# Reordering the start-up phase (conditioning load, PE warm-up, weight preparation, sum of squares) and rebuilding the gate-row broadcast and pooling schedule of the hybrid mixer kernel

A Trainium2 kernel in Tile, reviewed for correctness before it was run.

## The reference

~~~python
import jax, jax.numpy as jnp
from jax import lax
import numpy as np
D_MODEL = 1024
BATCH = 1
SEQ = 1024
DEPTH = 1
CTX_LEN = 256
GRID_W = 64
W_LRU = 1024
LRU_HEADS = 16
LRU_HEAD_DIM = W_LRU // LRU_HEADS
CONV_W = 4
LRU_C = 8.0
W_FFT = 512
FFT_GROUPS = 4
FFT_GROUP_DIM = W_FFT // FFT_GROUPS
W_POOL = 512
POOL_WINDOWS = (2, 4, 8, 16)
POOL_GROUPS = len(POOL_WINDOWS)
POOL_GROUP_DIM = W_POOL // POOL_GROUPS
N_BRANCH = 3
IN_COLS = 2 * W_LRU + 2 * W_FFT + 2 * W_POOL + N_BRANCH * D_MODEL
SPLIT_POINTS = tuple(int(v) for v in np.cumsum([W_LRU, W_LRU, W_FFT, W_FFT, W_POOL, W_POOL]))
RMS_EPS = 1e-6
POS_BASE = 10000.0
kernel_name = "hybrid_rglru_fourier_pool_dit"
def rms_norm(x, g):
    xf = x.astype(jnp.float32)
    y = xf * lax.rsqrt(jnp.mean(xf * xf, axis=-1, keepdims=True) + RMS_EPS)
    return (y * g.astype(jnp.float32)).astype(x.dtype)
def sincos_2d(n_tokens, d, dtype):
    rows = n_tokens // GRID_W
    gr, gc = jnp.meshgrid(jnp.arange(rows), jnp.arange(GRID_W), indexing="ij")
    quarter = d // 4
    omega = 1.0 / (POS_BASE ** (jnp.arange(quarter, dtype=jnp.float32) / quarter))
    def emb(p):
        ang = p.reshape(-1).astype(jnp.float32)[:, None] * omega[None, :]
        return jnp.concatenate([jnp.sin(ang), jnp.cos(ang)], axis=-1)
    return jnp.concatenate([emb(gr), emb(gc)], axis=-1).astype(dtype)
def in_split(h, w_in):
    z = h @ w_in
    u_lru, z_lru, u_fft, z_fft, u_pool, z_pool, gate_logits = jnp.split(z, SPLIT_POINTS, axis=-1)
    return u_lru, z_lru, u_fft, z_fft, u_pool, z_pool, gate_logits
def depthwise_conv(u, w, b):
    pad = CONV_W // 2
    out = lax.conv_general_dilated(
        u, w[:, None, :], window_strides=(1,), padding=[(pad, CONV_W - 1 - pad)],
        dimension_numbers=("NWC", "WIO", "NWC"), feature_group_count=u.shape[-1])
    return out + b
def block_diag(u, w, b):
    bsz, t, _ = u.shape
    uh = u.reshape(bsz, t, LRU_HEADS, LRU_HEAD_DIM)
    return jnp.einsum("bthi,hij->bthj", uh, w).reshape(bsz, t, W_LRU) + b
def lru_coeffs(xc, wa, ba, wx, bx, lam):
    r = jax.nn.sigmoid(block_diag(xc, wa, ba)).astype(jnp.float32)
    i = jax.nn.sigmoid(block_diag(xc, wx, bx)).astype(jnp.float32)
    log_a = -LRU_C * r * jax.nn.softplus(-lam.astype(jnp.float32))
    a = jnp.exp(log_a)
    b = jnp.sqrt(-jnp.expm1(2.0 * log_a)) * (i * xc.astype(jnp.float32))
    return a, b
def linear_scan(a, b, h0):
    def combine(lft, rgt):
        return lft[0] * rgt[0], rgt[0] * lft[1] + rgt[1]
    acc_a, acc_h = lax.associative_scan(combine, (a, b), axis=1)
    return acc_h + acc_a * h0[:, None, :]
def lru_direction(xc_ctx, xc_lat, wa, ba, wx, bx, lam, reverse):
    flip = (lambda t: jnp.flip(t, axis=1)) if reverse else (lambda t: t)
    a_c, b_c = lru_coeffs(flip(xc_ctx), wa, ba, wx, bx, lam)
    h_c = linear_scan(a_c, b_c, jnp.zeros((xc_ctx.shape[0], W_LRU), jnp.float32))
    a_l, b_l = lru_coeffs(flip(xc_lat), wa, ba, wx, bx, lam)
    h_l = linear_scan(a_l, b_l, h_c[:, -1])
    return flip(h_c), flip(h_l)
def fourier_mix(u, w):
    bsz, t, _ = u.shape
    ug = u.reshape(bsz, t, FFT_GROUPS, FFT_GROUP_DIM).astype(jnp.float32)
    f = jnp.fft.fft2(ug, axes=(1, 3), norm="ortho").real.astype(u.dtype)
    return jnp.einsum("btgi,gij->btgj", f, w).reshape(bsz, t, W_FFT)
def pool_mix(u, w, scale):
    bsz, t, _ = u.shape
    uf = u.astype(jnp.float32)
    cs = jnp.concatenate([jnp.zeros_like(uf[:, :1]), jnp.cumsum(uf, axis=1)], axis=1)
    pos = jnp.arange(t)
    parts = []
    for g, win in enumerate(POOL_WINDOWS):
        sl = slice(g * POOL_GROUP_DIM, (g + 1) * POOL_GROUP_DIM)
        lo = jnp.clip(pos - win // 2, 0, t)
        hi = jnp.clip(pos + win - win // 2, 0, t)
        csg = cs[..., sl]
        cnt = (hi - lo).astype(jnp.float32)[None, :, None]
        mean = (jnp.take(csg, hi, axis=1) - jnp.take(csg, lo, axis=1)) / cnt
        parts.append(mean - uf[..., sl])
    p = jnp.concatenate(parts, axis=-1).astype(u.dtype).reshape(bsz, t, POOL_GROUPS, POOL_GROUP_DIM)
    y = jnp.einsum("btgi,gij->btgj", p, w).reshape(bsz, t, W_POOL)
    return y * scale
def branch_merge(y_lru, z_lru, y_fft, z_fft, y_pool, z_pool, gate_logits, proj_a, proj_b, proj_c, w_out):
    ya = (y_lru * jax.nn.silu(z_lru)) @ proj_a
    yb = (y_fft * jax.nn.silu(z_fft)) @ proj_b
    yc = (y_pool * jax.nn.silu(z_pool)) @ proj_c
    g = jax.nn.sigmoid(gate_logits.reshape(gate_logits.shape[:-1] + (N_BRANCH, D_MODEL)))
    m = g[..., 0, :] * ya + g[..., 1, :] * yb + g[..., 2, :] * yc
    return m @ w_out
def setup_inputs(seed: int = 0) -> dict:
    key = jax.random.key(seed)
    ks = jax.random.split(key, 24)
    f32 = jnp.float32
    nrm = lambda k, shape, s: jax.random.normal(k, shape, f32) * s
    u = jax.random.uniform(ks[14], (DEPTH, 2, W_LRU), f32, minval=0.9, maxval=0.999)
    s = u ** (1.0 / LRU_C)
    lam = jnp.log(s) - jnp.log1p(-s)
    return {
        "x": nrm(ks[0], (BATCH, SEQ, D_MODEL), 1.0),
        "c": nrm(ks[1], (BATCH, D_MODEL), 1.0),
        "ctx": nrm(ks[2], (BATCH, CTX_LEN, D_MODEL), 1.0),
        "c_ctx": nrm(ks[3], (D_MODEL,), 1.0),
        "norm_g": 1.0 + nrm(ks[4], (DEPTH, D_MODEL), 0.02),
        "ada_w": nrm(ks[5], (DEPTH, D_MODEL, 3 * D_MODEL), 0.5 * D_MODEL ** -0.5),
        "ada_b": nrm(ks[6], (DEPTH, 3 * D_MODEL), 0.01),
        "w_in": nrm(ks[7], (DEPTH, D_MODEL, IN_COLS), D_MODEL ** -0.5),
        "conv_w": nrm(ks[8], (DEPTH, CONV_W, W_LRU), CONV_W ** -0.5),
        "conv_b": nrm(ks[9], (DEPTH, W_LRU), 0.01),
        "lru_wa": nrm(ks[10], (DEPTH, 2, LRU_HEADS, LRU_HEAD_DIM, LRU_HEAD_DIM), LRU_HEAD_DIM ** -0.5),
        "lru_ba": nrm(ks[11], (DEPTH, 2, W_LRU), 0.01),
        "lru_wx": nrm(ks[12], (DEPTH, 2, LRU_HEADS, LRU_HEAD_DIM, LRU_HEAD_DIM), LRU_HEAD_DIM ** -0.5),
        "lru_bx": nrm(ks[13], (DEPTH, 2, W_LRU), 0.01),
        "lru_lam": lam,
        "fft_w": nrm(ks[15], (DEPTH, FFT_GROUPS, FFT_GROUP_DIM, FFT_GROUP_DIM), FFT_GROUP_DIM ** -0.5),
        "pool_w": nrm(ks[16], (DEPTH, POOL_GROUPS, POOL_GROUP_DIM, POOL_GROUP_DIM), POOL_GROUP_DIM ** -0.5),
        "pool_scale": 1.0 + nrm(ks[17], (DEPTH, W_POOL), 0.02),
        "proj_a": nrm(ks[18], (DEPTH, W_LRU, D_MODEL), W_LRU ** -0.5),
        "proj_b": nrm(ks[19], (DEPTH, W_FFT, D_MODEL), W_FFT ** -0.5),
        "proj_c": nrm(ks[20], (DEPTH, W_POOL, D_MODEL), W_POOL ** -0.5),
        "w_out": nrm(ks[21], (DEPTH, D_MODEL, D_MODEL), D_MODEL ** -0.5),
        "final_g": 1.0 + nrm(ks[22], (D_MODEL,), 0.02),
    }
def reference(x, c, ctx, c_ctx, norm_g, ada_w, ada_b, w_in, conv_w, conv_b, lru_wa, lru_ba, lru_wx, lru_bx,
              lru_lam, fft_w, pool_w, pool_scale, proj_a, proj_b, proj_c, w_out, final_g):
    n_lat = x.shape[1]
    x = x + sincos_2d(n_lat, x.shape[-1], x.dtype)[None]
    for l in range(DEPTH):
        last = l == DEPTH - 1
        mod_lat = jax.nn.silu(c) @ ada_w[l] + ada_b[l]
        mod_ctx = jax.nn.silu(c_ctx) @ ada_w[l] + ada_b[l]
        sh_l, sc_l, gt_l = jnp.split(mod_lat, 3, axis=-1)
        sh_c, sc_c, gt_c = jnp.split(mod_ctx, 3, axis=-1)
        h_lat = rms_norm(x, norm_g[l]) * (1.0 + sc_l[:, None]) + sh_l[:, None]
        h_ctx = rms_norm(ctx, norm_g[l]) * (1.0 + sc_c) + sh_c
        ul_lru, zl_lru, ul_fft, zl_fft, ul_pool, zl_pool, gl = in_split(h_lat, w_in[l])
        uc_lru, zc_lru, uc_fft, zc_fft, uc_pool, zc_pool, gc = in_split(h_ctx, w_in[l])
        xc_lat = depthwise_conv(ul_lru, conv_w[l], conv_b[l])
        xc_ctx = depthwise_conv(uc_lru, conv_w[l], conv_b[l])
        hc_f, hl_f = lru_direction(xc_ctx, xc_lat, lru_wa[l, 0], lru_ba[l, 0], lru_wx[l, 0], lru_bx[l, 0],
                                   lru_lam[l, 0], False)
        hc_b, hl_b = lru_direction(xc_ctx, xc_lat, lru_wa[l, 1], lru_ba[l, 1], lru_wx[l, 1], lru_bx[l, 1],
                                   lru_lam[l, 1], True)
        y_lru_lat = (hl_f + hl_b).astype(x.dtype)
        out_lat = branch_merge(y_lru_lat, zl_lru, fourier_mix(ul_fft, fft_w[l]), zl_fft,
                               pool_mix(ul_pool, pool_w[l], pool_scale[l]), zl_pool, gl,
                               proj_a[l], proj_b[l], proj_c[l], w_out[l])
        if not last:
            y_lru_ctx = (hc_f + hc_b).astype(ctx.dtype)
            out_ctx = branch_merge(y_lru_ctx, zc_lru, fourier_mix(uc_fft, fft_w[l]), zc_fft,
                                   pool_mix(uc_pool, pool_w[l], pool_scale[l]), zc_pool, gc,
                                   proj_a[l], proj_b[l], proj_c[l], w_out[l])
            ctx = ctx + gt_c * out_ctx
        x = x + gt_l[:, None] * out_lat
    return rms_norm(x, final_g)
_first_inputs = setup_inputs
def setup_inputs(seed=0):
    import zlib
    import numpy as np
    out = dict(_first_inputs(seed))
    spreads = {}
    factors = {'ctx': 5.111,
     'norm_g': 4.188,
     'ada_b': 2.833,
     'conv_b': 6.999,
     'lru_ba': 8.0,
     'lru_bx': 8.0,
     'pool_scale': 8.0,
     'final_g': 2.867}
    for name, (base, spread) in spreads.items():
        noise = np.random.default_rng([zlib.crc32(name.encode()), seed]).standard_normal(out[name].shape)
        drawn = base * np.exp(spread * noise) if base else spread * noise
        out[name] = __import__('jax').numpy.asarray(drawn.astype(out[name].dtype))
    for name, factor in factors.items():
        out[name] = (out[name] * factor).astype(out[name].dtype)
    return out
_narrow_inputs = setup_inputs
def setup_inputs(seed=0):
    out = dict(_narrow_inputs(seed))
    wider = {'c_ctx': 3.81, 'lru_ba': 12.0, 'lru_bx': 10.01, 'pool_scale': 4.55, 'final_g': 3.22}
    for name, times in wider.items():
        mean = out[name].mean()
        out[name] = (mean + times * (out[name] - mean)).astype(out[name].dtype)
    return out
_drawn_inputs = setup_inputs
def setup_inputs(seed=0):
    import zlib
    import numpy as np
    out = dict(_drawn_inputs(seed))
    spreads = {}
    factors = {}
    for name, (base, spread) in spreads.items():
        noise = np.random.default_rng([zlib.crc32(name.encode()), seed]).standard_normal(out[name].shape)
        drawn = base * np.exp(spread * noise) if base else spread * noise
        out[name] = __import__('jax').numpy.asarray(drawn.astype(out[name].dtype))
    for name, factor in factors.items():
        out[name] = (out[name] * factor).astype(out[name].dtype)
    return out
~~~

## The kernel before

This version passed the check below.

Parts that the change does not touch are left out, as marked.

~~~python
from contextlib import ExitStack
import concourse.bass as bass
import concourse.tile as tile
from concourse import mybir
from concourse._compat import with_exitstack
F32 = mybir.dt.float32
F32R = mybir.dt.float32r
AF = mybir.ActivationFunctionType
ALU = mybir.AluOpType
D = 1024
T = 1024
TC = 256
NK = 8
HALF = 512
EPS = 1e-6
WINS = (2, 4, 8, 16)
O_NG, O_AB, O_CW, O_CB, O_BA, O_BX, O_LAM, O_PS = 0, 8, 32, 64, 72, 88, 104, 120
N_SMALL = 124
B_ULRU, B_ZLRU, B_UF, B_ZF, B_UP, B_ZP, B_G = 0, 8, 16, 20, 24, 28, 32
@with_exitstack
def tile_hybrid_mixer(
    ctx: ExitStack,
# ... lines 23 to 45 left out
):
    nc = tc.nc
    V, S, G, PE, SP = nc.vector, nc.scalar, nc.gpsimd, nc.tensor, nc.sync
    const = ctx.enter_context(tc.tile_pool(name="const", bufs=1))
    p4 = ctx.enter_context(tc.tile_pool(name="p4", bufs=36))
    praw = ctx.enter_context(tc.tile_pool(name="praw", bufs=3))
    pwt = ctx.enter_context(tc.tile_pool(name="pw", bufs=6))
    p2 = ctx.enter_context(tc.tile_pool(name="p2", bufs=10))
    p1 = ctx.enter_context(tc.tile_pool(name="p1", bufs=3))
    pacc = ctx.enter_context(tc.tile_pool(name="pacc", bufs=4, space=bass.MemoryType.PSUM))
    pd = ctx.enter_context(tc.tile_pool(name="pd", bufs=1, space=bass.MemoryType.DRAM))
    def f4(name, shape=(128, 1024), pool=None):
        return (pool or p4).tile(list(shape), F32, tag="t4", name=name)
    def f2(name, shape=(128, 512)):
        return p2.tile(list(shape), F32, tag="t2", name=name)
    def r4(name, shape=(128, 1024), pool=None):
        return (pool or p4).tile(list(shape), F32R, tag="t4", name=name)
    def r2(name, shape=(128, 512)):
        return p2.tile(list(shape), F32R, tag="t2", name=name)
    def acc(name):
        return pacc.tile([128, 1024], F32, tag="acc", name=name)
    kept = {}
    stores, late = [], 0
    def keep(key, t, part=slice(0, 1024)):
        if key not in kept:
            kept[key] = pd.tile([128, 1024], F32, tag="k_" + key, name="k_" + key)
# ... lines 72 to 104 left out
    class Weight:
        def __init__(self, name, src, shape=(128, NK, 128), pools=(praw, pwt, pwt)):
            self.name, self.shape, self.pools = name, shape, pools
            self.raw = f4(name + "_f", shape, pools[0])
            SP.dma_start(out=self.raw, in_=src)
        def mk(self):
            self.hi, self.lo = (r4(self.name + n, self.shape, p) for n, p in zip(("_h", "_l"), self.pools[1:]))
            return self.hi
        def low(self, eng):
            eng.tensor_tensor(self.lo, self.raw, f(self.hi), op=ALU.subtract)
            self.raw = None
        def ready(self, eng="act", low="dve"):
            if self.raw is not None:
                self.mk()
                split(self.hi, self.lo, self.raw, eng, low)
                self.raw = None
            return self
    class Queue:
        AHEAD = 2
        def __init__(self, items):
            self.items, self.made, self.pos = items, [], 0
        def load(self, n):
            while len(self.made) < min(n, len(self.items)):
# ... lines 128 to 136 left out
        def take(self, key, eng="act", ahead=1, low="dve"):
            assert self.items[self.pos][0] == key, (key, self.items[self.pos][0])
            self.load(self.pos + 1 + max(self.AHEAD, ahead))
            w = self.made[self.pos][1].ready(eng, low)
            for n in range(ahead):
                if self.pos + 1 + n < len(self.made):
                    self.made[self.pos + 1 + n][1].ready(eng, low)
            self.made[self.pos] = (key, None)
            self.pos += 1
            return w
    def mm3(o, pairs, first=True, last=True):
        n = len(pairs)
        for i, (wh, wl, xh, xl) in enumerate(pairs):
            PE.matmul(out=o, lhsT=wl, rhs=xh, start=first and i == 0, stop=False)
            PE.matmul(out=o, lhsT=wh, rhs=xl, start=False, stop=False)
            PE.matmul(out=o, lhsT=wh, rhs=xh, start=False, stop=last and i == n - 1)
    sml = const.tile([128, N_SMALL], F32, name="sml")
    pos = const.tile([128, 320], F32, name="pos")
    ones = const.tile([128, 128], F32, name="ones")
    edge = const.tile([128, 26], F32, name="edge")
    eps = const.tile([128, 1], F32, name="eps")
    sc = const.tile([128, 160], F32, name="sc")
    b1 = sc[:, 0:8]
    gsc, shc = ([[const.tile([128, 1], F32, name=f"{n}{v}_{k}") for k in range(NK)] for v in range(2)]
                for n in ("gsc", "shc"))
    gtc = sc[:, 40:48]
    c8 = sc[:, 48:64]
    c4 = sc[:, 64:80]
    tmp = [sc[:, 80 + 16 * i:96 + 16 * i] for i in range(4)]
    rss = sc[:, 144:160]
    ht = {}
    ch = [None] * 2
    cl = [None] * 2
    def hs(k, h):
        return tuple(t[:, h * HALF:(h + 1) * HALF] for t in ht[k])
# ... lines 172 to 176 left out
    KK = (128, NK, 128)
# ... lines 178 to 184 left out
    ET = mybir.EngineType
    REST = {ET.DVE, ET.Activation, ET.Pool, ET.SP}
    with tc.manual_schedule(engines={ET.PE}):
# ... lines 188 to 196 left out
        warm = p2.tile([128, 512], F32, tag="t2", name="warm")
        G.memset(warm, 0.5)
        G.memset(ones, 1.0)
        act(rss[:, 0:1], eps, AF.Silu)
        xt = [f4(f"x{k}") for k in range(NK)]
        sb = [f4("sb0"), None]
        ada_t, wt, cx = {}, {}, []
        H = [slice(0, HALF), slice(HALF, T)]
        def load_ada(n):
            ada_t[n] = f4(f"ada{n}")
            SP.dma_start(out=ada_t[n], in_=ada[n])
        FIRST, NEXT, LAST = ("z0", "z1", "z2", "z3"), ("z4", "z5"), ("z6", "z7")
        chunks = []
        def load_chunk(c):
            chunks.append(Weight(f"wc{c}", w_in[B_ZLRU:B_ZLRU + 4, :, 2 * c:2 * c + 2, :].rearrange("b p k o -> p b k o"),
                                 (128, 4, 2, 128), CHUNK_POOLS[c]))
        CHUNK_POOLS = ((praw, pwt, pwt),) * 3 + ((praw, p4, p4),)
        def load_w(nm):
            wt[nm] = Weight("w" + nm, item(nm)[1], KK, (praw, p4, p4))
        crow = f4("crow", (1, 1024))
        SP.dma_start(out=crow, in_=cc[0:1, :])
        SP.dma_start(out=pos, in_=k_pos)
        for k in range(NK):
            SP.dma_start(out=xt[k], in_=xT[k])
            if k == 0:
                SP.dma_start(out=sml, in_=small)
            load_ada(8 + k)
            if k in (0, 2, 4):
                load_chunk(k // 2)
        SP.dma_start(out=edge, in_=k_edge)
        def add_pos(k, eng=V):
            v = xt[k].rearrange("p (r c) -> p r c", c=64)
            if k < 4:
                e = pos[:, k * 16:(k + 1) * 16].unsqueeze(2).to_broadcast([128, 16, 64])
            else:
                e = pos[:, 64 + (k - 4) * 64:64 + (k - 3) * 64].unsqueeze(1).to_broadcast([128, 16, 64])
            eng.tensor_tensor(v, v, e, op=ALU.add)
        rstd = f4("rstd")
        junk = p2.tile([128, 1024], mybir.dt.bfloat16, tag="t2", name="junk")
        bz = p1.tile([128, 8], F32, tag="t1", name="bz")
        pre_ps = acc("warm")
        def warm_up(n):
            for _ in range(n):
                PE.matmul(out=pre_ps[:, 0:512], lhsT=warm[:, 0:128], rhs=warm, start=True, stop=True)
        def rstd_part(vs, pss):
            for v, ps in zip(vs, pss):
                act(v, ps, AF.Ln, scale=1.0 / D, bias=eps)
            for v in vs:
                act(v, v, AF.Exp, scale=-0.5)
        def dot(t, v, dst):
            stt(junk, t, 1.0, sb[v], ALU.mult, ALU.mult, accum_out=dst)
        def dot_scale(k, v):
            t = ada_t.pop(8 + k)
# ... lines 250 to 252 left out
        def dot_shift(k, v):
            s_ = shc[v][k]
            dot(ada_t.pop(k), v, s_)
            tt(s_, s_, sml[:, O_AB + k:O_AB + k + 1], ALU.add)
        xs = {}
        def xs_hi(k):
            xs[k] = r4(f"xh{k}"), r4(f"xl{k}")
            act(xs[k][0], xt[k], scale=gsc[0][k])
        def xs_lo(k):
            stt(xs[k][1], xt[k], gsc[0][k], f(xs[k][0]), ALU.mult, ALU.subtract)
        def h_scaled(k):
            stt(xt[k], xt[k], gsc[0][k], rstd, ALU.mult, ALU.mult)
            ht[k] = r4(f"hh{k}"), r4(f"hl{k}")
            act(ht[k][0], xt[k], bias=shc[0][k])
        def h_lo(k):
            stt(ht[k][1], xt[k], shc[0][k], f(ht[k][0]), ALU.add, ALU.subtract)
            xt[k] = None
        def wave(k, ws, src):
            for n in range(3):
                for nm, hi, lo in ws:
                    o = pacc_t[nm]
                    for h in range(2):
                        x = src[k][n == 2][:, H[h]]
                        PE.matmul(out=bank(o, h), lhsT=lo if n == 1 else hi, rhs=x,
                                  start=k == 0 and n == 0, stop=k == NK - 1 and n == 2)
        def chunk(k, names):
            w = chunks[k // 2]
            return [(nm, w.hi[:, b, k % 2, :], w.lo[:, b, k % 2, :]) for b, nm in enumerate(FIRST) if nm in names]
        def whole(k, names):
            return [(nm, wt[nm].hi[:, k, :], wt[nm].lo[:, k, :]) for nm in names]
        def bank(o, h):
            return o[h] if isinstance(o, list) else o[:, H[h]]
        lam = sml[:, O_LAM:O_LAM + 16]
        t0, t1, t2, t3 = tmp
        def decay_exp():
            V.tensor_scalar(t0, lam, -1.0, 0.0, op0=ALU.mult, op1=ALU.add)
            tt(t1, t0, lam, ALU.min)
            act(t1, t1, AF.Exp)
        def decay():
            V.tensor_scalar(t0, t0, 0.0, 0.0, op0=ALU.max, op1=ALU.add)
            V.tensor_scalar(t2, t1, 2.0, 0.0, op0=ALU.add, op1=ALU.add)
            V.reciprocal(t2, t2)
            tt(t1, t1, t2, ALU.mult)
            tt(t2, t1, t1, ALU.mult)
            V.tensor_scalar(t3, t2, 1.0 / 15, 0.0, op0=ALU.mult, op1=ALU.add)
            for n in (13, 11, 9, 7, 5, 3):
                stt(t3, t3, 1.0 / n, t2, ALU.add, ALU.mult)
            stt(t3, t3, 1.0, t1, ALU.add, ALU.mult)
            stt(t0, t3, 2.0, t0, ALU.mult, ALU.add)
            V.tensor_scalar(c8, t0, -8.0, 0.0, op0=ALU.mult, op1=ALU.add)
            V.tensor_scalar(c4, t0, 4.0, 0.0, op0=ALU.mult, op1=ALU.add)
        warm_up(1)
        for h in range(2):
            PE.matmul(out=pre_ps[:, H[h]], lhsT=ones[0:1, :], rhs=crow[:, H[h]], start=True, stop=True)
        act(sb[0], pre_ps, AF.Silu)
        V.tensor_scalar(b1, sml[:, O_AB + 8:O_AB + 16], 1.0, 0.0, op0=ALU.add, op1=ALU.add)
        crow = None
        warm_up(0)
        sqs, zv = None, {}
        pacc_t = {"z0": acc("z0"), "z1": acc("z1"), "z2": acc("z2"), "z3": acc("z3")}
        def copy_out(nm):
            zv[nm] = [f2(f"v{nm}_{h}") for h in range(2)]
            o = pacc_t.pop(nm)
            for h in range(2):
                S.copy(zv[nm][h], bank(o, h))
        def scaled_by_norm(nm, eng=V):
            if nm not in zv:
                o = pacc_t.pop(nm)
                t = f4("v" + nm)
                zv[nm] = [t[:, H[h]] for h in range(2)]
                for h in range(2):
                    tt(zv[nm][h], bank(o, h), rstd[:, H[h]], ALU.mult)
                return
            for h in range(2):
                eng.tensor_tensor(zv[nm][h], zv[nm][h], rstd[:, H[h]], op=ALU.mult)
        sq = {}
        def squares_add(k):
            if k:
                tt(sq[0], sq[0], sq[k], ALU.add)
                del sq[k]
        add_pos(0)
        for k in range(NK):
            dot_scale(k, 0)
            if k == 0:
                chunks[0].ready()
            xs_hi(k)
            sq[k] = f4(f"sq{k}")
            act(sq[k], xt[k], AF.Square)
            if k < NK - 1:
                add_pos(k + 1)
            if k:
                squares_add(k - 1)
            xs_lo(k)
            if k % 2 and k < NK - 1:
                chunks[k // 2 + 1].ready()
            if k == 0:
                load_chunk(3)
            if k == 3:
                load_w("z4")
            if k == 4:
                load_w("z5")
            if 1 < k < 6:
                load_ada(k - 2)
            if k < NK - 1:
                wave(k, chunk(k, FIRST), xs)
        act(rss[:, 0:1], eps, AF.Ln)
        wt["z4"].ready()
        wave(7, chunk(7, ["z2"]), xs)
        copy_out("z2")
        wave(7, chunk(7, ["z0"]), xs)
        ps = acc("ss")
        ps = [ps[:, sl] for sl in H]
        for n, t in enumerate((sq[0], sq[7])):
            for h in range(2):
                PE.matmul(out=ps[h], lhsT=ones, rhs=t[:, H[h]], start=n == 0, stop=n == 1)
        sq.clear()
        copy_out("z0")
        wave(7, chunk(7, ["z1"]), xs)
        rstd_part([rstd[:, H[0]], rstd[:, H[1]]], ps)
        copy_out("z1")
        wave(7, chunk(7, ["z3"]), xs)
        dot_shift(0, 0)
        load_ada(4)
        dot_shift(1, 0)
        load_ada(5)
        wt["z5"].ready()
        dot_shift(2, 0)
        load_ada(6)
        dot_shift(3, 0)
        load_ada(7)
        load_w("z6")
        load_w("z7")
        decay_exp()
        for nm in NEXT:
            pacc_t[nm] = acc(nm)
        for k in range(NK):
            wave(k, whole(k, NEXT), xs)
            del xs[k]
        shs = p1.tile([128, NK, 2], F32R, tag="t1", name="shs")
        def shift_parts():
            sh = p1.tile([128, NK], F32, tag="t1", name="sh")
            for k in range(NK):
                V.tensor_copy(sh[:, k:k + 1], shc[0][k])
            V.tensor_copy(shs[:, :, 0], sh)
            tt(shs[:, :, 1], sh, f(shs[:, :, 0]), ALU.subtract)
        def shifted():
            psb = acc("psb")
            for k in range(NK):
                w, r = chunks[k // 2], k % 2
                for n, p in enumerate((w.hi, w.lo)):
                    PE.matmul(out=psb[0:2, 0:HALF], lhsT=shs[:, k, :], rhs=p[:, :, r, :],
                              start=k == 0 and n == 0, stop=k == NK - 1 and n == 1)
            for b, nm in enumerate(NEXT):
                w = wt.pop(nm)
                o = psb[0:2, HALF + b * 128:HALF + (b + 1) * 128]
                for k in range(NK):
                    for n, p in enumerate((w.hi, w.lo)):
                        PE.matmul(out=o, lhsT=shs[:, k, :], rhs=p[:, k, :],
                                  start=k == 0 and n == 0, stop=k == NK - 1 and n == 1)
            chunks.clear()
            return psb
        def shift_columns(psb):
            row = f4("row")
            S.copy(row[0:2, 0:768], psb[0:2, 0:768])
            for b in range(6):
                PE.matmul(out=psb[:, 768 + b:769 + b], lhsT=row[0:2, b * 128:(b + 1) * 128], rhs=ones[0:2, 0:1],
                          start=True, stop=True)
        def first_done(ns):
            for n in ns:
                nm = (FIRST + NEXT)[n]
                for h, v in enumerate(zv.pop(nm)):
                    act(v, v, AF.Silu, bias=bz[:, n:n + 1])
                    keep(nm, v, H[h])
        def ZA(j):
            z = f4(f"sz{j}")
            o = pacc_t.pop(f"z{j}")
            if isinstance(o, list):
                for h in range(2):
                    act(z[:, H[h]], o[h], AF.Silu)
            else:
                act(z, o, AF.Silu)
            keep(f"z{j}", z)
        rc = rstd[:, 0:TC]
        def ctx_square():
            sq = f4("sqc")
            act(sq, cx[0].rearrange("p k t -> p (k t)"), AF.Square)
            for n in range(2):
                tt(sq[:, 0:HALF], sq[:, 0:HALF], sq[:, HALF:T], ALU.add)
                act(sq[:, HALF:T], cx[1][:, 2 * n:2 * n + 2, :].rearrange("p k t -> p (k t)"), AF.Square)
            for n in (HALF, TC):
                tt(sq[:, 0:n], sq[:, 0:n], sq[:, n:2 * n], ALU.add)
            return sq
        def ctx_sum(sq):
            psc = acc("ssc")
            PE.matmul(out=psc[:, 0:TC], lhsT=ones, rhs=sq[:, 0:TC], start=True, stop=True)
            return psc
        def load_ctx():
            for i in range(2):
                cx.append(f4(f"cx{i}", (128, 4, TC)))
                SP.dma_start(out=cx[i], in_=cT[i])
        scaled_by_norm("z3")
        for nm in LAST:
            pacc_t[nm] = acc(nm)
        for k in range(NK):
            h_scaled(k)
            if k + 4 < NK:
                dot_shift(k + 4, 0)
            if k:
                h_lo(k - 1)
            if k in (1, 3):
                wt[LAST[k // 2]].ready()
            if k == 4:
                shift_parts()
        h_lo(NK - 1)
        for nm in NEXT:
            scaled_by_norm(nm)
        for k in range(NK):
            if k < NK - 1:
                wave(k, whole(k, LAST), ht)
            else:
                for nm in LAST:
                    wave(k, whole(k, [nm]), ht)
            if k == 3:
                psb = shifted()
            if k == 5:
                shift_columns(psb)
        for nm in ("z0", "z1", "z2"):
            scaled_by_norm(nm)
        sb[1] = f4("sb1")
        SP.dma_start(out=sb[1], in_=cc[1:2, :].to_broadcast([128, 1024]))
        S.copy(bz[:, 0:6], psb[:, 768:774])
        act(sb[1], sb[1], AF.Silu)
        ZA(6)
        ZA(7)
        first_done((3, 4, 5))
        first_done((0, 1, 2))
        strict.close()
        wt.clear()
        def ctx_scale(k):
            v = cx[k // 4][:, k % 4, :]
            stt(v, v, gsc[1][k], rc, ALU.mult, ALU.mult)
            act(v, v, bias=shc[1][k])
        cst, ready = {}, set()
        def ctx_dots(k):
            load_ada(8 + k)
            dot_scale(k, 1)
            ready.add(("d", k))
        def ctx_shifts(k):
            load_ada(k)
            dot_shift(k, 1)
            ready.add(("s", k))
        def ctx_squares():
            cst["sq"] = ctx_square()
        def ctx_norms():
            ps = ctx_sum(cst.pop("sq"))
            rstd_part([rc], [ps[:, 0:TC]])
            ready.add("n")
        def ctx_parts(i):
            assert "n" in ready and all({("d", k), ("s", k)} <= ready for k in range(4 * i, 4 * i + 4))
            ch[i], cl[i] = (r4(f"c{n}{i}", (128, 4, TC)) for n in "hl")
            for k in range(4 * i, 4 * i + 4):
                ctx_scale(k)
            split(ch[i], cl[i], cx[i])
            cx[i] = None
            ready.add(("c", i))
        def decays():
            decay()
            ready.add("a")
        LANES = slice(0, 64), slice(64, 128)
        DIRS = (0, 1)
        def col(v, j, d):
            return v[:, d * 8 + j:d * 8 + j + 1]
        def conv(o, u, n, j):
            act(o, u[:, 0:n], bias=sml[:, O_CB + j:O_CB + j + 1], scale=sml[:, O_CW + 16 + j:O_CW + 17 + j])
            for i in (0, 1, 3):
                cw = sml[:, O_CW + i * 8 + j:O_CW + i * 8 + j + 1]
                if i < 2:
                    stt(o[:, 2 - i:n], u[:, 0:n - 2 + i], cw, o[:, 2 - i:n], ALU.mult, ALU.add)
                else:
                    stt(o[:, 0:n - 1], u[:, 1:n], cw, o[:, 0:n - 1], ALU.mult, ALU.add)
        lrus = {}
        def lru(j):
            t = lrus[j] = {}
            def weights():
                wf = p1.tile([128, 2, 128], F32, tag="t1", name=f"bd{j}_f")
                SP.dma_start(out=wf, in_=bdw[j])
                w = r2(f"bd{j}", (128, 4, 128))
                t["wh"], t["wl"] = w[:, 0:2], w[:, 2:4]
                split(t["wh"], t["wl"], wf)
            def taken_in():
                t["c"] = p1.tile([128, TC], F32, tag="t1", name=f"xcc{j}")
                conv(t["c"], t.pop("cps"), TC, j)
                t["x"] = f4(f"xc{j}")
                conv(t["x"], t.pop("ps"), T, j)
            def parts():
                cs = r2(f"xs{j}", (128, 2, TC))
                t["ch"], t["cl"] = cs[:, 0, :], cs[:, 1, :]
                split(t["ch"], t["cl"], t["c"])
                t["xh"], t["xl"] = r4(f"xh{j}"), r4(f"xl{j}")
                split(t["xh"], t["xl"], t["x"])
            def both(os, kind, xh, xl):
                k = "ri".index(kind)
                for n, (w, v) in enumerate(((t["wl"], xh), (t["wh"], xl), (t["wh"], xh))):
                    for x in range(2):
                        PE.matmul(out=os[x], lhsT=w[LANES[x], k, :], rhs=v[LANES[x]], start=n == 0, stop=n == 2)
            def bias(x, kind):
                b = (O_BA if kind == "r" else O_BX) + 2 * j + x
                return sml[:, b:b + 1]
            def gates_c():
                o = t["oc"] = acc(f"bdc{j}")
                ch_, cl_ = t.pop("ch"), t.pop("cl")
                for k in range(2):
                    both([o[:, x * HALF + k * TC:x * HALF + (k + 1) * TC] for x in range(2)], "ri"[k], ch_, cl_)
            def gate(kind):
                os = [acc(f"bd{kind}{j}_{x}") for x in range(2)]
                for x in range(2):
                    t["o", x, kind] = os[x]
# ... lines 570 to 574 left out
            def sigmoid_c():
# ... lines 576 to 583 left out
                i = g[:, 2 * TC:].rearrange("p (d t) -> p d t", d=2)
                tt(i, i, t.pop("c").unsqueeze(1).to_broadcast([128, 2, TC]), ALU.mult)
            def sigmoid(x, kind):
                o = t.pop(("o", x, kind))
# ... lines 588 to 637 left out
            P = lambda f, *a: lambda: f(*a)
# ... lines 639 to 655 left out
        def pool(g, u):
# ... lines 657 to 667 left out
            sf = p1.tile([128, 16], F32, tag="t1", name=f"sf{g}")
# ... lines 669 to 711 left out
        TW = (774, 1024, 512)
# ... lines 713 to 751 left out
        def load_fold(g):
            w = fetch(f"UF{g}", f4(f"fo{g}"))
            fh, fl = r4(f"fh{g}"), r4(f"fl{g}")
            ex = p1.tile([128, 2, 128], F32R, tag="t1", name=f"ex{g}")
# ... lines 756 to 760 left out
        def S1(g):
# ... lines 762 to 772 left out
            xe = p1.tile([128, 2, 128], F32R, tag="t1", name=f"xe{g}")
            split(xe[:, 0, :], xe[:, 1, :], o2[:, 0:128])
            ff["a", g] = (ah, al, xe)
        ysb, ysc = [None] * 4, [None] * 4
        def bsplit(y, name):
            h, l = r4(name + "h"), r4(name + "l")
            split(h, l, y)
            return h, l
        def S2(g):
            ah, al, xe = ff.pop(("a", g))
            c_, sv = acc(f"ce{g}"), acc(f"sv{g}")
            ce, co = c_[:, 0:258], c_[:, HALF:HALF + 256]
            for cls, dst in ((0, ce), (1, co), (2, sv[:, 0:256]), (3, sv[:, 256:512])):
# ... lines 786 to 792 left out
            c = f4(f"cs{g}")
            S.copy(c[:, 0:513:2], ce[:, 0:257])
            S.copy(c[:, 1:512:2], co)
            sv = sv[:, 0:512].rearrange("p (e k) -> p k e", e=2)
            y = f4(f"yb{g}")
# ... lines 798 to 805 left out
        pw = {}
        def load_poolw():
            raw = f2("pwf")
            SP.dma_start(out=raw, in_=gw[:, 1, :, :].rearrange("p g o -> p (g o)"))
            pw["h"], pw["l"] = r2("pwh"), r2("pwl")
            split(pw["h"], pw["l"], raw)
        def load_pool(g):
            q = fetch(f"UP{g}", f4(f"pp{g}"))
            ff["p", g] = r4(f"ph{g}"), r4(f"pl{g}")
# ... lines 815 to 818 left out
        def MP(g):
            ph, pl = ff.pop(("p", g))
            o = acc(f"mp{g}")
            sl = slice(g * 128, (g + 1) * 128)
            for h in range(2):
# ... lines 824 to 828 left out
        def load_gate(b, d):
            gates[b, d] = fetch("hig"[b] + str(d), f4(f"gt{b}_{d}"))
        def PB(b, d):
            key = "bc"[b]
# ... lines 833 to 835 left out
            ys = (ysb, ysc)[b]
            o = acc(f"p{b}_{d}")
            g0 = 4 * (d % 2)
            for h in range(2):
# ... lines 840 to 845 left out
            if b == 1:
                macc[d] = g
            else:
                tt(macc[d], macc[d], g, ALU.add)
                keep(f"m{d}", macc.pop(d))
        wp = {}
        yh, yl = [None] * NK, [None] * NK
        def load_y(k):
            y = fetch(f"y{k}", f4(f"yf{k}"))
# ... lines 855 to 857 left out
        def load_m(d):
            mtot[d] = fetch(f"m{d}", f4(f"mt{d}"))
            load_gate(2, d)
        mh, ml = [None] * 8, [None] * 8
        def merge(d, o):
            g, m = gates.pop((2, d)), mtot.pop(d)
            tt(g, g, o, ALU.mult)
            tt(m, m, g, ALU.add)
            mh[d], ml[d] = r4(f"mh{d}"), r4(f"ml{d}")
            split(mh[d], ml[d], m)
        woh, wol = [None] * 8, [None] * 8
        wof = {}
        def load_wo(k):
            wof[k] = Weight(f"wo{k}", wo[k], (128, 1024), (praw,) + ((pwt, pwt) if k < 3 else (p4, p4)))
        def split_wo(k):
            w = wof.pop(k)
            tt(w.raw, w.raw, gt["b"], ALU.mult)
            w.ready()
            woh[k], wol[k] = w.hi, w.lo
        diag, gt = {}, {}
        def load_ident():
            diag["i"] = p1.tile([128, 128], F32, tag="t1", name="ident")
            SP.dma_start(out=diag["i"], in_=k_mat[:, 128:256])
        def gate_rows():
            assert gate["n"] == 8
            ps = acc("gt")
            gt["b"] = f4("gtb")
            for h in range(2):
                dg = f2(f"dg{h}", (128, 4, 128))
                tt(dg, diag["i"].unsqueeze(1).to_broadcast([128, 4, 128]),
                   gtc[:, 4 * h:4 * h + 4].unsqueeze(2).to_broadcast([128, 4, 128]), ALU.mult)
                PE.matmul(out=ps[:, H[h]], lhsT=ones, rhs=dg.rearrange("p d c -> p (d c)"), start=True, stop=True)
            S.copy(gt["b"], ps)
        def load_sbg():
            gate["s"] = f4("sbg")
            SP.dma_start(out=gate["s"], in_=cc[0:1, :].to_broadcast([128, 1024]))
            act(gate["s"], gate["s"], AF.Silu)
        gate = dict(n=0)
        def gate_step(d):
            t = f4(f"adg{d}")
            SP.dma_start(out=t, in_=ada[16 + d])
            stt(t, t, 1.0, gate["s"], ALU.mult, ALU.mult, accum_out=gtc[:, d:d + 1])
            tt(gtc[:, d:d + 1], gtc[:, d:d + 1], sml[:, O_AB + 16 + d:O_AB + 17 + d], ALU.add)
            gate["n"] += 1
            if d == 7:
                del gate["s"]
        def halves(*keys):
            return [(k, h) for k in keys for h in range(2)]
        others = ("UF0 UP0 i0 i1 UF1 UP1 i2 i3 UF2 UP2 i4 i5 UF3 UP3 i6 i7 ZF0 ZF1 h0 h1 ZF2 ZF3 h2 h3 "
                  "h4 h5 h6 h7 g0 g1 g2 g3 g4 g5 g6 g7").split()
        units = halves("ZP0", "ZP1", "ZP2", "ZP3")
        LRU_AT = {}
        for j in range(NK):
            LRU_AT[j] = len(units)
            units += halves(f"u{j}", *others[4 * j:4 * j + 4])
        units += halves("g4") + ["m0"] + halves("g5") + ["m1", "m2"] + halves("g6") + ["m3"] + halves("g7")
        units += ("c0 c1 s0 c2 s1 t0 c3 s2 t1 c4 s3 t2 c5 t3 c6 c7 b0 b1 b2 b3 b4 b5 b6 b7").split()
        units += halves(*[f"pa{n}" for n in range(NK)])
        pos_of = {u: n for n, u in enumerate(units)}
        wkeys = []
        for u in units:
            if isinstance(u, tuple):
                if u[1] == 0:
                    wkeys.append(u[0])
            elif u[0] in "bc" and int(u[1]) % 2 == 0:
                wkeys.append(f"p{u[0]}{int(u[1]) // 2}")
        queue = Queue([item(k) for k in wkeys])
        branch = {"m": MP, "s": S1, "t": S2, "c": lambda d: PB(1, d), "b": lambda d: PB(0, d)}
        ev, aft = {}, {}
        def on(u, func, *a, table=ev):
            u = pos_of[u] if not isinstance(u, int) else u
            table.setdefault(u, []).append(lambda: func(*a))
        on(0, load_ctx)
        for k in range(NK):
            on(k // 2, ctx_dots, k)
            on(k // 2 + 1, ctx_shifts, k)
        on(2, ctx_squares)
        on(5, ctx_norms)
        on(6, ctx_parts, 0)
        on(6, ctx_parts, 1)
        on(8, decays)
        AT = (("w", 0), ("in_", 1), ("sp", 1), ("gc", 5), ("gr", 5), ("sc", 5), ("s0r", 5), ("s1r", 5),
              ("gi", 7), ("s0i", 7), ("s1i", 7), ("ec", 8), ("e0", 8), ("e1", 8), ("qc", 8), ("q0", 8),
              ("q1", 8), ("kc", 8), ("k0", 8), ("z", 8), ("k1", 9), ("y", 9))
        for j in range(NK):
            pieces = lru(j)
            for k, n in AT:
                on(LRU_AT[j] + n, pieces[k], table=ev if k == "w" else aft)
        on(pos_of["g4", 0] - 2, load_poolw)
        on(pos_of["g4", 0], load_dft)
        on(pos_of["g5", 0], group_dft)
        for n in range(4):
            on(pos_of[f"m{n}"] - 3, load_pool, n)
            on(pos_of[f"m{n}"] - 2, load_z, "p", n)
            on(pos_of[f"s{n}"] - 4, load_fold, n)
            on(pos_of[f"t{n}"] - 2, load_z, "f", n)
        on(pos_of["g6", 0], load_tabs)
        on(pos_of["g7", 0], split_tabs)
        for d in range(NK):
            on(pos_of[f"c{d}"] - 3, load_gate, 1, d)
            on(pos_of[f"b{d}"] - 3, load_gate, 0, d)
        A0 = pos_of["pa0", 0]
        for k in range(NK):
            on(A0 - 9 + k, load_y, k)
            on(pos_of[f"pa{k}", 0] - 3, load_m, k)
        on(pos_of["g4", 0] - 40, load_sbg)
        for d in range(NK):
            on(pos_of["g4", 0] - 38 + 2 * d, gate_step, d)
        on(A0, load_ident)
        on(A0 + 2, gate_rows)
        for k in range(3):
            on(A0 + 10 + k, load_wo, k)
            on(A0 + 12 + k, split_wo, k)
        queue.start()
        for st, unit in enumerate(units):
            flush_stores(st)
            late = st + 1
            for p in ev.pop(st, ()):
                p()
            if isinstance(unit, tuple):
                half_block(*unit)
                if unit[1]:
                    evac(unit[0])
            else:
                branch[unit[0]](int(unit[1]))
            for p in aft.pop(st, ()):
                p()
        late = 0
        flush_stores(len(units))
        assert not ev and not aft, (ev.keys(), aft.keys())
        for k in range(NK):
            yh[k] = yl[k] = None
        for k in range(3, NK):
            load_wo(k)
            split_wo(k)
        strict.enter_context(tc.manual_schedule(engines=REST))
        fgt = f4("fgt")
        SP.dma_start(out=fgt, in_=fg.to_broadcast([128, 1024]))
        colt = f2("colt")
        SP.dma_start(out=colt, in_=k_col)
        xp = {}
        def load_res(i):
            xp[i] = f4(f"xr{i}", pool=praw)
            er = f2(f"er{i}")
            SP.dma_start(out=xp[i], in_=xn[i * 128:(i + 1) * 128, :])
            for r in range(2):
                SP.dma_start(out=er[r * 64:(r + 1) * 64, :],
                             in_=k_row[2 * i + r:2 * i + r + 1, :].to_broadcast([64, 512]))
            G.tensor_tensor(xp[i][:, 0:512], xp[i][:, 0:512], er, op=ALU.add)
            G.tensor_tensor(xp[i][:, 512:1024], xp[i][:, 512:1024], colt, op=ALU.add)
# ... lines 1008 to 1010 left out
        def WO(i, ks, first, last):
            if first:
                po[i] = acc(f"o{i}")
            for h in range(2):
                sl = slice(h * HALF, (h + 1) * HALF)
                mm3(po[i][:, sl], [(mh[k][:, i * 128:(i + 1) * 128], ml[k][:, i * 128:(i + 1) * 128],
                                    woh[k][:, sl], wol[k][:, sl]) for k in ks], first=first, last=last)
        def finish(i):
# ... lines 1019 to 1029 left out
            for h in range(2):
                sl = slice(h * HALF, (h + 1) * HALF)
                stt(q[:, sl], r[:, sl], ss[:, 0:1], fgt[:, sl], ALU.mult, ALU.mult)
                SP.dma_start(out=out[i * 128:(i + 1) * 128, sl], in_=q[:, sl])
        CUTS = ((0, 512), (512, 768), (768, 1024))
        def finish_last(i):
            r = xp.pop(i)
            ss = rss[:, 0:4]
            parts = []
            for n, (lo, hi) in enumerate(CUTS):
                o = acc(f"o{i}_{n}")
                mm3(o[:, 0:hi - lo], [(mh[k][:, i * 128:(i + 1) * 128], ml[k][:, i * 128:(i + 1) * 128],
                                       woh[k][:, lo:hi], wol[k][:, lo:hi]) for k in range(NK)])
                if n == 0:
                    finish(i - 1)
                p, q = f2(f"rp{n}"), f4(f"rq{n}", (128, 512))
                p, q = p[:, 0:hi - lo], q[:, 0:hi - lo]
                parts.append((p, q))
# ... lines 1048 to 1056 left out
            for n in (2, 0, 1):
# ... lines 1058 to 1060 left out
                elif n:
                    V.tensor_scalar(q, p, ss[:, 2:3], 0.0, op0=ALU.mult, op1=ALU.add)
                else:
                    act(q, p, scale=ss[:, 2:3])
                (SP if n else S).dma_start(out=out[i * 128:(i + 1) * 128, lo:hi], in_=q)
        for k in range(NK):
            for i in range(4):
# ... lines 1068 to 1139 left out
_NAMES = ["xT", "cT", "cc", "ada", "w_in", "bdw", "gw", "pa", "pb", "pc", "wo", "small", "fg", "xn", "k_pos", "k_mat",
          "k_tab", "k_edge", "k_row", "k_col"]
def kernel(**inputs):
# ... lines 1143 to 1146 left out
    for name, a in zip(_NAMES, _layout(inputs)):
        arrays[f"in_{name}"] = a
        args.append(nc.dram_tensor(f"in_{name}", a.shape, mybir.dt.from_np(a.dtype), kind="ExternalInput").ap())
    args.append(nc.dram_tensor("out", (T, D), F32, kind="ExternalOutput").ap())
# ... lines 1151 to 1155 left out
~~~

## The change

The change shortens the start of the kernel. The conditioning vector is broadcast by DMA instead of through a ones matmul, and sixteen dummy matmuls warm the tensor engine while the first loads arrive. The z5 weights are split earlier, and the last square is folded in on the vector engine so that the norm needs half the ones matmuls. Later, the output gate is transposed and broadcast through a small DRAM tile instead of a diagonal matmul, and the pooling matmuls are spread between the g6 halves with earlier loads.

~~~diff
--- before.py
+++ after.py
@@ -212,16 +212,17 @@
                                  (128, 4, 2, 128), CHUNK_POOLS[c]))
         CHUNK_POOLS = ((praw, pwt, pwt),) * 3 + ((praw, p4, p4),)
         def load_w(nm):
             wt[nm] = Weight("w" + nm, item(nm)[1], KK, (praw, p4, p4))
-        crow = f4("crow", (1, 1024))
-        SP.dma_start(out=crow, in_=cc[0:1, :])
-        SP.dma_start(out=pos, in_=k_pos)
+        SP.dma_start(out=sb[0], in_=cc[0:1, :].to_broadcast([128, 1024]))
+        load_ada(8)
         for k in range(NK):
             SP.dma_start(out=xt[k], in_=xT[k])
             if k == 0:
+                SP.dma_start(out=pos, in_=k_pos)
                 SP.dma_start(out=sml, in_=small)
-            load_ada(8 + k)
+            else:
+                load_ada(8 + k)
             if k in (0, 2, 4):
                 load_chunk(k // 2)
         SP.dma_start(out=edge, in_=k_edge)
         def add_pos(k, eng=V):
@@ -300,15 +301,11 @@
             stt(t3, t3, 1.0, t1, ALU.add, ALU.mult)
             stt(t0, t3, 2.0, t0, ALU.mult, ALU.add)
             V.tensor_scalar(c8, t0, -8.0, 0.0, op0=ALU.mult, op1=ALU.add)
             V.tensor_scalar(c4, t0, 4.0, 0.0, op0=ALU.mult, op1=ALU.add)
-        warm_up(1)
-        for h in range(2):
-            PE.matmul(out=pre_ps[:, H[h]], lhsT=ones[0:1, :], rhs=crow[:, H[h]], start=True, stop=True)
-        act(sb[0], pre_ps, AF.Silu)
+        act(sb[0], sb[0], AF.Silu)
         V.tensor_scalar(b1, sml[:, O_AB + 8:O_AB + 16], 1.0, 0.0, op0=ALU.add, op1=ALU.add)
-        crow = None
-        warm_up(0)
+        warm_up(16)
         sqs, zv = None, {}
         pacc_t = {"z0": acc("z0"), "z1": acc("z1"), "z2": acc("z2"), "z3": acc("z3")}
         def copy_out(nm):
             zv[nm] = [f2(f"v{nm}_{h}") for h in range(2)]
@@ -356,27 +353,27 @@
             if k < NK - 1:
                 wave(k, chunk(k, FIRST), xs)
         act(rss[:, 0:1], eps, AF.Ln)
         wt["z4"].ready()
+        wt["z5"].ready()
         wave(7, chunk(7, ["z2"]), xs)
         copy_out("z2")
         wave(7, chunk(7, ["z0"]), xs)
+        wave(7, chunk(7, ["z1"]), xs)
         ps = acc("ss")
         ps = [ps[:, sl] for sl in H]
-        for n, t in enumerate((sq[0], sq[7])):
-            for h in range(2):
-                PE.matmul(out=ps[h], lhsT=ones, rhs=t[:, H[h]], start=n == 0, stop=n == 1)
+        squares_add(7)
+        for h in range(2):
+            PE.matmul(out=ps[h], lhsT=ones, rhs=sq[0][:, H[h]], start=True, stop=True)
         sq.clear()
         copy_out("z0")
-        wave(7, chunk(7, ["z1"]), xs)
         rstd_part([rstd[:, H[0]], rstd[:, H[1]]], ps)
         copy_out("z1")
         wave(7, chunk(7, ["z3"]), xs)
         dot_shift(0, 0)
         load_ada(4)
         dot_shift(1, 0)
         load_ada(5)
-        wt["z5"].ready()
         dot_shift(2, 0)
         load_ada(6)
         dot_shift(3, 0)
         load_ada(7)
@@ -471,12 +468,11 @@
                 wave(k, whole(k, LAST), ht)
             else:
                 for nm in LAST:
                     wave(k, whole(k, [nm]), ht)
-            if k == 3:
+            if k == 5:
                 psb = shifted()
-            if k == 5:
-                shift_columns(psb)
+        shift_columns(psb)
         for nm in ("z0", "z1", "z2"):
             scaled_by_norm(nm)
         sb[1] = f4("sb1")
         SP.dma_start(out=sb[1], in_=cc[1:2, :].to_broadcast([128, 1024]))
@@ -873,22 +869,16 @@
             w = wof.pop(k)
             tt(w.raw, w.raw, gt["b"], ALU.mult)
             w.ready()
             woh[k], wol[k] = w.hi, w.lo
-        diag, gt = {}, {}
-        def load_ident():
-            diag["i"] = p1.tile([128, 128], F32, tag="t1", name="ident")
-            SP.dma_start(out=diag["i"], in_=k_mat[:, 128:256])
+        gt = {}
         def gate_rows():
             assert gate["n"] == 8
-            ps = acc("gt")
+            row = pd.tile([8, 128], F32, tag="k_gt", name="k_gt")
+            SP.dma_start(out=row.rearrange("d p -> p d"), in_=gtc)
             gt["b"] = f4("gtb")
-            for h in range(2):
-                dg = f2(f"dg{h}", (128, 4, 128))
-                tt(dg, diag["i"].unsqueeze(1).to_broadcast([128, 4, 128]),
-                   gtc[:, 4 * h:4 * h + 4].unsqueeze(2).to_broadcast([128, 4, 128]), ALU.mult)
-                PE.matmul(out=ps[:, H[h]], lhsT=ones, rhs=dg.rearrange("p d c -> p (d c)"), start=True, stop=True)
-            S.copy(gt["b"], ps)
+            SP.dma_start(out=gt["b"].rearrange("p (d c) -> p d c", c=128),
+                         in_=row.unsqueeze(0).to_broadcast([128, 8, 128]))
         def load_sbg():
             gate["s"] = f4("sbg")
             SP.dma_start(out=gate["s"], in_=cc[0:1, :].to_broadcast([128, 1024]))
             act(gate["s"], gate["s"], AF.Silu)
@@ -909,9 +899,9 @@
         LRU_AT = {}
         for j in range(NK):
             LRU_AT[j] = len(units)
             units += halves(f"u{j}", *others[4 * j:4 * j + 4])
-        units += halves("g4") + ["m0"] + halves("g5") + ["m1", "m2"] + halves("g6") + ["m3"] + halves("g7")
+        units += halves("g4") + ["m0"] + halves("g5") + ["m1", ("g6", 0), "m2", ("g6", 1), "m3"] + halves("g7")
         units += ("c0 c1 s0 c2 s1 t0 c3 s2 t1 c4 s3 t2 c5 t3 c6 c7 b0 b1 b2 b3 b4 b5 b6 b7").split()
         units += halves(*[f"pa{n}" for n in range(NK)])
         pos_of = {u: n for n, u in enumerate(units)}
         wkeys = []
@@ -942,13 +932,13 @@
         for j in range(NK):
             pieces = lru(j)
             for k, n in AT:
                 on(LRU_AT[j] + n, pieces[k], table=ev if k == "w" else aft)
-        on(pos_of["g4", 0] - 2, load_poolw)
+        on(pos_of["g4", 0] - 3, load_poolw)
         on(pos_of["g4", 0], load_dft)
         on(pos_of["g5", 0], group_dft)
         for n in range(4):
-            on(pos_of[f"m{n}"] - 3, load_pool, n)
+            on(pos_of[f"m{n}"] - 5, load_pool, n)
             on(pos_of[f"m{n}"] - 2, load_z, "p", n)
             on(pos_of[f"s{n}"] - 4, load_fold, n)
             on(pos_of[f"t{n}"] - 2, load_z, "f", n)
         on(pos_of["g6", 0], load_tabs)
@@ -962,9 +952,8 @@
             on(pos_of[f"pa{k}", 0] - 3, load_m, k)
         on(pos_of["g4", 0] - 40, load_sbg)
         for d in range(NK):
             on(pos_of["g4", 0] - 38 + 2 * d, gate_step, d)
-        on(A0, load_ident)
         on(A0 + 2, gate_rows)
         for k in range(3):
             on(A0 + 10 + k, load_wo, k)
             on(A0 + 12 + k, split_wo, k)
~~~

## The check

The check is the build for the chip, then a run in the instruction-level simulator with its race detector on. The run must end, and the outputs must be finite and agree with the reference within bounds. The ways it can end:

A. it passes
B. a data race: two accesses to the same memory (SBUF, PSUM or DRAM) that nothing orders, a PSUM bank conflict among them
C. a semaphore race: a wait that different increments can meet, or an increment or clear that is not ordered with a wait and can change what the wait sees
D. deadlock or hang: instructions wait on each other for ever, whether the build finds the cycle, the simulator stops, or the run times out
E. NaN or inf turns up in an output or on the way
F. wrong values: finite, but they differ from the reference by more than the check allows
G. a read of memory that was never written or still holds another tile's data, or an access out of bounds
H. the build refuses the kernel: no space, an operand or instruction that the hardware rules do not allow, or a check of the builder such as low-precision accumulation
I. the chip stops the program with an error

## The review, before the run

The greatest risk is the slot budget of `p4` (`bufs=36`, one tag `t4`). The start-up phase holds it nearly full, and the change moves an allocation inside it.

**p4 slots at `wt["z5"].ready()`.** Live after the eight-trip loop:
- `xt`: 8, needed by `h_scaled`.
- `sb0`: 1, needed by `dot_shift` up to index 7.
- `xs` hi and lo: 16, needed by the NEXT waves.
- Chunk 3 hi and lo: 2 (`CHUNK_POOLS` gives it `(praw, p4, p4)`), needed by `shifted()`.
- `ada0` to `ada3`: 4, from `if 1 < k < 6: load_ada(k - 2)`.
- `sq[0]` and `sq[7]`: 2.

That is 33. `rstd` is not counted, because its first write is in `rstd_part`. `ada8` to `ada15` are already consumed.

`wt["z4"].ready()` adds two, giving 35. `wt["z5"].ready()` now follows directly: `z5` hi takes slot 36 and `z5` lo needs a 37th.

In the old order the two squares were gone before z5 and `rstd` had taken one slot. The count was 8+1+16+2+4+2+1+2 = 36, an exact fit.

**Can anything free a slot first?**
- `z5` lo is written on DVE (`low="dve"`).
- `sq[7]` is released only after `squares_add(7)`, a `tt` that follows it in the code. `tt` is VectorE work, since it also reads PSUM elsewhere.
- `sq[0]` waits for the ones matmul, which needs that same add.
- The `ada` tiles are freed by `dot_shift`, later still on DVE.
- `xs` is freed by NEXT waves, which need z5 itself.
- `xt`, `sb0` and chunk 3 live longer.

The phase ends with `strict.close()`, and the later re-entry is `tc.manual_schedule(engines=REST)`, with DVE in `REST`. The first entry is in omitted lines, but the same mode is the natural reading. DVE then keeps code order, so `z5` lo waits for a release that stands behind it on its own engine. If DVE were free to reorder, `squares_add(7)` could go first and the cycle would vanish.

**Other places checked.**
- `praw` (3): at k=4 it holds chunk 3, z4 and z5. Chunk 3 is split at k=5. This fits.
- PSUM (4 accumulators): `pre_ps` has only PE writers and is released before `z3` needs the fourth slot. `acc("ss")` takes the slot of `z2` after `copy_out("z2")`. This fits.
- `sb[0]` is fully written by the broadcast DMA before the in-place Silu. The same form already serves `sb[1]`.
- `warm_up(16)` reads `warm`, which GpSimd memsets. The result is never read, and `start=True` each time leaves no stale accumulation.
- Sum of squares: `sq[0]` now includes `sq[7]` before one `start=True, stop=True` matmul per half. The value is equivalent.
- `shifted()` at k=5 and `shift_columns` after the loop keep `psb` as a third accumulator beside z6 and z7. Chunks and z4/z5 weights stay alive a little longer, with room once `xs` is gone.
- `gate_rows`: element `[p, d]` of `gtc` goes to `row[d, p]` and is read back at column `d*128+p`, matching the old diagonal product. The DRAM tile orders write and read through Tile. The write is element-strided, 1024 descriptors, slow but far below the descriptor limit.
- Unit list: g6 keeps its half 0 before half 1, and the weight key order is unchanged.
- `load_pool` five units ahead keeps up to three hi/lo pairs alive where two were before. This is extra `p4` pressure in the second phase, where the slack is not visible.

No numeric path changes precision, and no new unordered access is visible.

The least trusted place is the pair of adjacent `wt["z4"].ready()` and `wt["z5"].ready()` lines ahead of `squares_add(7)`: 37 tiles in 36 slots.

Chances: A 17%, B 2%, C 1%, D 70%, E 1%, F 2%, G 2%, H 4%, I 1%.

Forecast: D

## The result

The version deadlocked.

~~~text
DeadlockException: Deadlock detected!
Tile wz5_l_476 (needed by I-478, InstTensorTensor from kernel.py::104) is waiting for a slot of tag 't4' of pool 'p4' (bufs=36); all of that tag's slots are held by ada0_281, ada1_323, ada2_361, ada3_401, sb0_133, sq0_204, sq7_466, wc3_h_397, wc3_l_398, wz4_h_471, wz4_l_472, wz5_h_475, x0_125, x1_126, x2_127, x3_128, x4_129, x5_130, x6_131, x7_132, xh0_201, xh1_236, xh2_273, xh3_309, xh4_351, xh5_389, xh6_429, xh7_463, xl0_202, xl1_237, xl2_274, xl3_310, xl4_352, xl5_390, xl6_430, xl7_464.
If the tiles on a line above must be live at the same time, raise bufs= for their tag or give some of them another tag.
  line 1140, in kernel: with tile.TileContext(nc, schedule_with_timeline_sim=True) as tc:
~~~

## The repair

A later version passed the same check. Against the failing version:

~~~diff
--- before.py
+++ after.py
@@ -348,37 +348,37 @@
                 load_w("z4")
             if k == 4:
                 load_w("z5")
             if 1 < k < 6:
                 load_ada(k - 2)
             if k < NK - 1:
                 wave(k, chunk(k, FIRST), xs)
         act(rss[:, 0:1], eps, AF.Ln)
         wt["z4"].ready()
-        wt["z5"].ready()
         wave(7, chunk(7, ["z2"]), xs)
         copy_out("z2")
         wave(7, chunk(7, ["z0"]), xs)
         wave(7, chunk(7, ["z1"]), xs)
         ps = acc("ss")
         ps = [ps[:, sl] for sl in H]
         squares_add(7)
         for h in range(2):
             PE.matmul(out=ps[h], lhsT=ones, rhs=sq[0][:, H[h]], start=True, stop=True)
         sq.clear()
         copy_out("z0")
         rstd_part([rstd[:, H[0]], rstd[:, H[1]]], ps)
         copy_out("z1")
         wave(7, chunk(7, ["z3"]), xs)
         dot_shift(0, 0)
         load_ada(4)
         dot_shift(1, 0)
         load_ada(5)
+        wt["z5"].ready()
         dot_shift(2, 0)
         load_ada(6)
         dot_shift(3, 0)
         load_ada(7)
         load_w("z6")
         load_w("z7")
         decay_exp()
         for nm in NEXT:
             pacc_t[nm] = acc(nm)
~~~

## Which parts matter

Each of these was run through the same check:

- only the part of the repair at lines 376 to 376 (from `dot_shift(2, 0)`) of the failing version: deadlocked, as before

## Why

**The fault.** The change moved `wt["z5"].ready()` to directly after `wt["z4"].ready()`, ahead of the code that frees slots. Pool `p4` has `bufs=36` and every `f4`/`r4` tile in it shares the tag `t4`.

**The count.** The tool's holder list is:
- `x0` to `x7`: 8
- `xh0` to `xh7` and `xl0` to `xl7`: 16
- `sb0`: 1
- `wc3_h` and `wc3_l`: 2
- `ada0` to `ada3`: 4, from `if 1 < k < 6: load_ada(k - 2)`
- `sq0` and `sq7`: 2
- `wz4_h` and `wz4_l`: 2
- `wz5_h`: 1

That is 36. `wz5_l` is the 37th and is the waiter. The instruction that needs it is an `InstTensorTensor`, which fits the low-half subtraction with the default `low="dve"`.

**The order.** In code the waiter stands at `wt["z5"].ready()`. Every release of a holder stands after it:
- `sq7` ends with `squares_add(7)`.
- `sq0` ends with the ones matmul, which reads the result of that add.
- `ada0` ends with `dot_shift(0, 0)`, and the other `ada` tiles with later `dot_shift` calls.
- The `xs` tiles end with the NEXT waves, which need z5 itself.
- `wz4`, `wz5_h` and chunk 3 are last read in `shifted()`.
- The `x` tiles and `sb0` last into the later `h_scaled`, `h_lo` and `dot_shift` loop.

`squares_add(7)` and `dot_shift` are VectorE work behind the waiting write. If VectorE keeps code order, neither can pass it, so no slot ever frees.

**The repair.** It deletes the early `wt["z5"].ready()` and puts the call back after `load_ada(5)`, where the passing version had it. By then `sq0` and `sq7` are gone and `rstd` has taken one slot. `ada0` and `ada1` have been replaced by `ada4` and `ada5`. The count is 8+16+1+2+4+1+2+2 = 36, an exact fit. This cures the ordering rather than silencing the check, but it leaves no slack.

**Which line decides.** Adding only the later call deadlocked as before. That is what the code predicts: `ready()` begins with `if self.raw is not None:`, and the early call has already set `self.raw = None`, so a second call does nothing. The deletion is therefore the effective half. The deletion alone was not run. It would leave z5 without `hi` and `lo`, which `whole(k, NEXT)` reads, so both halves are needed.

The rest of the change stayed in the version that passed: the broadcast load, `warm_up(16)`, the folded square, the earlier z1 wave, the later `shifted()`, the DRAM gate row and the new pooling order. The check found no fault in any of it.

**Not settled.** The first entry of `manual_schedule` with VectorE and the definitions of `tt` and `stt` are in left-out lines, so it is inferred that these helpers run on VectorE in strict code order there. The deadlock agrees with it, since an earlier `squares_add(7)` would have freed `sq7`. Leaving z5 early and moving `squares_add(7)` ahead of it was not run. It would free `sq7` for `wz5_l`, but `rstd` would then need a slot from `sq0`.

The tool's suggestion of a larger `bufs` was not run either. The printed pools already take about 203 KiB per partition (36+3+6 tiles of 4 KiB, 10 of 2 KiB, 3 of 1 KiB) before constants. The Trainium skill page "SBUF — State Buffer" gives about 208 KiB usable, so a 37th 4 KiB slot probably does not fit.

## On a chip

The build stops with `DeadlockException`, so no program from this version reaches a chip. The objection is real all the same: by the code, 37 tiles must be live in 36 slots under that order. Nothing shown runs this order on a chip.

## The review in hindsight

The review was right. The deciding step was the slot count at the moved call: 33 live tiles, two more for z4, then "`z5` hi takes slot 36 and `z5` lo needs a 37th". The tool's holder list matches that inventory tile for tile, including the absence of `rstd`.

The second step was to ask of each holder what would free it, and to place that release against the waiter: `squares_add(7)` and `dot_shift` later on VectorE, the NEXT waves needing z5 itself. That turned a full pool into a deadlock.

The link to strict VectorE order was inferred from `strict.close()` and `REST`, and the review said so. It also noted that free reordering would dissolve the cycle. Its findings of safety for the other edits agree with the later version, which kept them and passed.

## What to carry to other kernels

When a change hoists a preparation step, count the live tiles of its tag at the new place, and note which releases it has jumped over. If the pool was exactly full after that step in the old order, the step has no room at a new place where it has jumped over more releases than other allocations: here four releases (`sq7`, `sq0`, `ada0`, `ada1`) against three allocations (`rstd`, `ada4`, `ada5`). For each holder, find the instruction that frees it and check whether it, or anything it waits for, stands behind the waiting write on the same engine where that engine keeps code order (as under `manual_schedule`), or depends on the result of that write; the release of at least one holder must be clear of both. When a step that runs only once is moved back, delete the early call: here adding the later call alone changed nothing.
